# A change to a kernel

A Trainium2 kernel in raw Bass. Each change is traced through the code before it is run; then its result is given, and at the end why.

## The inputs

From the reference program:

~~~python
D_MODEL = 1024
BATCH = 1
SEQ = 1024
DEPTH = 2
PLE_DIM = 256
N_HEADS_DIFF = 4
DIFF_HEAD_DIM = 128
DIFF_HALF = DIFF_HEAD_DIM // 2
N_HEADS_FOX = 4
FOX_HEAD_DIM = 128
DIFF_W = N_HEADS_DIFF * DIFF_HEAD_DIM
FOX_W = N_HEADS_FOX * FOX_HEAD_DIM
MIX_W_EVEN = DIFF_W + FOX_W
EVEN_IN = 3 * DIFF_W + 3 * FOX_W + N_HEADS_FOX
Q_BLOCK = 128
GLA_HEADS = 4
GLA_DK = (D_MODEL // 2) // GLA_HEADS
GLA_DV = D_MODEL // GLA_HEADS
GLA_LOWRANK = 16
GLA_GATE_NORM = 16.0
GLA_CHUNK = 64
MIX_W_ODD = GLA_HEADS * GLA_DV
ODD_IN = 2 * GLA_HEADS * GLA_DK + 2 * GLA_HEADS * GLA_DV + GLA_LOWRANK
D_FF = 4 * D_MODEL
EPS = 1e-6
N_EVEN = (DEPTH + 1) // 2
N_ODD = DEPTH // 2
kernel_name = "hybrid_diff_fox_gla_trunk"
_drawn_inputs = setup_inputs
def setup_inputs(seed: int = 0) -> dict:
    key = jax.random.key(seed)
    ks = jax.random.split(key, 32)
    def nrm(k, shape, scale):
        return jax.random.normal(k, shape, jnp.float32) * scale
    def gain(k, shape):
        return 1.0 + 0.02 * jax.random.normal(k, shape, jnp.float32)
    return {
        "x": nrm(ks[0], (BATCH, SEQ, D_MODEL), 1.0),
        "p": nrm(ks[1], (DEPTH, BATCH, SEQ, PLE_DIM), 1.0),
        "norm_mix": gain(ks[2], (DEPTH, D_MODEL)),
        "norm_mlp": gain(ks[3], (DEPTH, D_MODEL)),
        "norm_ple": gain(ks[4], (DEPTH, D_MODEL)),
        "norm_final": gain(ks[5], (D_MODEL,)),
        "even_w_in": nrm(ks[6], (N_EVEN, D_MODEL, EVEN_IN), D_MODEL ** -0.5),
        "even_b_f": jax.random.uniform(ks[7], (N_EVEN, N_HEADS_FOX), jnp.float32, 1.0, 4.0),
        "lam_q1": nrm(ks[8], (N_EVEN, DIFF_HALF), 0.1),
        "lam_k1": nrm(ks[9], (N_EVEN, DIFF_HALF), 0.1),
        "lam_q2": nrm(ks[10], (N_EVEN, DIFF_HALF), 0.1),
        "lam_k2": nrm(ks[11], (N_EVEN, DIFF_HALF), 0.1),
        "diff_subln": gain(ks[12], (N_EVEN, DIFF_HEAD_DIM)),
        "even_w_o": nrm(ks[13], (N_EVEN, MIX_W_EVEN, D_MODEL), MIX_W_EVEN ** -0.5),
        "odd_w_in": nrm(ks[14], (N_ODD, D_MODEL, ODD_IN), D_MODEL ** -0.5),
        "odd_w_gk": nrm(ks[15], (N_ODD, GLA_LOWRANK, GLA_HEADS * GLA_DK), GLA_LOWRANK ** -0.5),
        "odd_b_gk": nrm(ks[16], (N_ODD, GLA_HEADS * GLA_DK), 0.1),
        "gla_onorm": gain(ks[17], (N_ODD, GLA_DV)),
        "odd_w_o": nrm(ks[18], (N_ODD, MIX_W_ODD, D_MODEL), MIX_W_ODD ** -0.5),
        "w_up": nrm(ks[19], (DEPTH, D_MODEL, D_FF), D_MODEL ** -0.5),
        "w_down": nrm(ks[20], (DEPTH, D_FF, D_MODEL), D_FF ** -0.5),
        "w_ple_gate": nrm(ks[21], (DEPTH, D_MODEL, D_MODEL), D_MODEL ** -0.5),
        "w_ple_proj": nrm(ks[22], (DEPTH, PLE_DIM, D_MODEL), PLE_DIM ** -0.5),
    }
def setup_inputs(seed=0):
    import zlib
    import numpy as np
    out = dict(_drawn_inputs(seed))
    spreads = {}
    factors = {'norm_ple': 49.634,
     'norm_final': 7.282,
     'lam_k1': 8.0,
     'lam_q2': 8.0,
     'diff_subln': 5.114,
     'odd_b_gk': 3.101,
     'gla_onorm': 30.901,
     'norm_mlp': 2.786}
    for name, (base, spread) in spreads.items():
        noise = np.random.default_rng([zlib.crc32(name.encode()), seed]).standard_normal(out[name].shape)
        drawn = base * np.exp(spread * noise) if base else spread * noise
        out[name] = __import__('jax').numpy.asarray(drawn.astype(out[name].dtype))
    for name, factor in factors.items():
        out[name] = (out[name] * factor).astype(out[name].dtype)
    return out
~~~

## The kernel

This version passes the check below. Parts that the changes do not touch are left out, as marked.

~~~python
from contextlib import ExitStack
import concourse.bass as bass
from concourse import mybir
from concourse.alu_op_type import AluOpType as ALU
F32 = mybir.dt.float32
F32R = mybir.dt.float32r
I32 = mybir.dt.int32
ACT = mybir.ActivationFunctionType
AX = mybir.AxisListType.X
ds = bass.ds
P = 128
D = 1024
SEQ = 1024
KT = D // P
HALF = SEQ // 2
NQT = SEQ // P
# ... lines 17 to 26 left out
HEADS = 8
DIFF_HEADS = 4
GLA_HEADS = 4
DK = 128
DV = 256
LOWRANK = 16
LEVELS = 7
EPS = 1e-6
# ... lines 35 to 41 stand in the diff
O_ORDER = [0, 1, 2, 4, 5, 6, 3, 7]
PANELS_MIX = 1 + 3 * HEADS
PANELS_LAYER = PANELS_MIX + KT + 4 + KT
PANELS = 2 * PANELS_LAYER
LATE = 4
# ... lines 47 to 75 left out
class Idx:
# ... lines 77 to 90 left out
    def at(self, add=0):
# ... lines 92 to 95 left out
    def cols(self, n, scale=None, add=0):
        s = self.times(n if scale is None else scale)
        return ds(s.at(add), n)
class Chain:
    def __init__(self, eng, sem):
        self.eng, self.sem, self.base, self.n = eng, sem, Idx(0), 0
    def link(self, ins):
        self.n += 1
        ins.then_inc(self.sem, 1)
        self.eng.wait_ge(self.sem, self.base.at(self.n))
    def enter(self, reg, steps, start=0):
        self.saved = (self.base, self.n)
        self.base, self.n = self.base + Idx(self.n - steps * start, [(steps, reg)]), 0
    def leave(self, iterations, steps):
        assert self.n == steps, (self.n, steps)
        base, n = self.saved
        self.base, self.n = base, n + iterations * steps
# ... lines 113 to 125 left out
PLAN = [plan_layer(0), plan_layer(1)]
# ... lines 127 to 185 left out
def build_trunk(nc, x_t, p_t, panels, folds, gains, b_f, lam_vec, g_sub, w_gk, b_gk, g_on, out_t):
    m_dram = nc.dram_tensor("level_masks", [P, 8 * P], F32, kind="Internal").ap()
    h_dram = nc.dram_tensor("h_spill", [KT, P, SEQ], F32, kind="Internal").ap()
    hid_dram = nc.dram_tensor("hidden", [SUBS, 4, P, HALF], F32, kind="Internal").ap()
    ctx = ExitStack()
    with ctx:
# ... lines 192 to 200 left out
        def sb(name, shape, dt=F32):
            return ctx.enter_context(nc.sbuf_tensor(name, shape, dt))
        def sem(name):
            return ctx.enter_context(nc.semaphore(name))
        m = overlay(
            [("a_hi", [P, KT, SEQ], F32R), ("a_lo", [P, KT, SEQ], F32R)],
            [("p_raw", [P, 2, SEQ], F32), ("p_skip", [P, 6, SEQ], F32), ("pp", [P, KT, SEQ], F32)],
# ... lines 208 to 213 left out
        m = overlay(
            [("b_hi", [P, KT, SEQ], F32R), ("b_lo", [P, KT, SEQ], F32R)],
            [("o_raw", [P, KT, SEQ], F32),
             ("pt_hi", [P, NQT, 256], F32R), ("pt_lo", [P, NQT, 256], F32R),
             ("v_t", [P, SEQ], F32), ("c_row", [P, SEQ], F32),
             ("q_raw", [P, SEQ], F32), ("k_raw", [P, SEQ], F32)],
            [("o_below", [P, 7, SEQ], F32), ("lmask_built", [P, 8, P], F32)],
            [("o_raw1", [P, KT, SEQ], F32),
             ("dec", [P, SEQ], F32), ("lev", [P, SEQ], F32), ("att", [P, SEQ], F32),
             ("q_dec", [P, SEQ], F32), ("k_dec", [P, SEQ], F32), ("k_tok", [P, SEQ], F32),
             ("gl_t", [P, SEQ], F32), ("resets", [P, SEQ], F32)],
# ... lines 225 to 233 left out
        m = overlay(
            [("h", [P, KT, SEQ], F32)],
            [("q_hi", [P, SEQ], F32R), ("q_lo", [P, SEQ], F32R), ("k_hi", [P, SEQ], F32R),
             ("k_lo", [P, SEQ], F32R), ("v_hi", [P, NQT, P], F32R), ("v_lo", [P, NQT, P], F32R),
             ("prob", [P, 2, SEQ], F32)],
            [("q_t", [P, SEQ], F32), ("k_t", [P, SEQ], F32), ("vg_t", [P, 2, SEQ], F32),
             ("v_tok", [P, NQT, DV], F32), ("b_cum", [P, SEQ], F32), ("lmask", [P, 8, P], F32)],
        )
        h, prob = m["h"], m["prob"]
        q_hi, q_lo, k_hi, k_lo, v_hi, v_lo = (m[n] for n in ("q_hi", "q_lo", "k_hi", "k_lo", "v_hi", "v_lo"))
        q_t, k_t, vg_t, v_tok, b_cum, lmask = (m[n] for n in ("q_t", "k_t", "vg_t", "v_tok", "b_cum", "lmask"))
        wraw = sb("wraw", [P, 2, KT, P])
        whi = sb("whi", [P, 2, KT, P], F32R)
        wlo = sb("wlo", [P, 2, KT, P], F32R)
        rstd = sb("rstd", [P, SEQ])
        m = overlay([("sumsq", [P, 2, HALF], F32)],
                    [("q2_rest", [P, SEQ], F32R)])
        sumsq, q2_rest = m["sumsq"], m["q2_rest"]
        m = overlay([("zt", [P, 2, HALF], F32), ("zs", [P, 2, HALF], F32)],
                    [("cm", [P, SEQ], F32R), ("q1_rest", [P, SEQ], F32R)])
# ... lines 254 to 264 stand in the diff
        wgk_all = sb("wgk_all", [LOWRANK, GLA_HEADS * DK])
        wgk_h = sb("wgk_h", [LOWRANK, DK])
        lam_in = k_raw[:, 0:256]
        QS = 0
        ONE, NEGLAM = 8, 9
        GSUB, BF, BGK, GON = 10, 11, 12, 16
        LAM1, LAM2 = 18, 19
        NEG, L, RL = 20, 24, 28
        C2 = 32
        SEL = 36
# ... lines 275 to 278 left out
        s_ps = ctx.enter_context(nc.psum_tensor("s_ps", [P, 2, SEQ], F32))
        to_ps = ctx.enter_context(nc.psum_tensor("to_ps", [P, SEQ], F32))
        BANKS = [{"A": s_ps[:, 0, 0:HALF], "B": s_ps[:, 0, HALF:SEQ], "D": s_ps[:, 1, 0:HALF], "E": s_ps[:, 1, HALF:SEQ]},
                 {"A": gemm_ps[:, 0], "B": gemm_ps[:, 1], "D": to_ps[:, 0:HALF], "E": to_ps[:, HALF:SEQ]}]
        C12 = [zs[:, 0], zs[:, 1]]
        C22, C21, C11 = sumsq[:, 0], zt[:, 0], sumsq[:, 1]
        SUM_U2 = [zs[:, 0], sumsq[:, 0], zt[:, 1], rstd[:, 0:HALF]]
        SUM_P7 = [zs[:, 1], sumsq[:, 1], zt[:, 0], rstd[:, HALF:SEQ]]
        G_PART, T_PART = rstd[:, 0:HALF], rstd[:, HALF:SEQ]
# ... lines 288 to 297 left out
        gp_const, lam_exp, ph_ready = sem("gp_const"), sem("lam_exp"), sem("ph_ready")
        v_step, a_step, g_step = sem("v_step"), sem("a_step"), sem("g_step")
# ... lines 300 to 302 left out
        scores_ready, negmax_ready, exp_ready, w_ready = (sem("scores_ready"), sem("negmax_ready"),
# ... lines 304 to 307 left out
        pv_ready, o_evacuated = sem("pv_ready"), sem("o_evacuated")
        sub_sq, sub_sum, sub_ms, sub_root, sub_done = (sem("sub_sq"), sem("sub_sum"), sem("sub_ms"),
                                                       sem("sub_root"), sem("sub_done"))
        fl_ready, fl_log, fl_done = sem("fl_ready"), sem("fl_log"), sem("fl_done")
        cm_hi_ready, cm_lo_ready = sem("cm_hi_ready"), sem("cm_lo_ready")
# ... lines 313 to 340 left out
        def task(hd, i, mp, diff):
            if diff:
                return hd.times(2 * NQT) + (2 * i + mp)
            return hd.times(NQT) + (DIFF_HEADS * NQT + i)
# ... lines 345 to 349 left out
        def map_rows(mp):
            return slice(64 * mp, 64 * mp + 64)
# ... lines 352 to 416 left out
        def row_place(i, n):
            first = HALF * (i % 2) if i < 4 else 0
            return slice(first, first + n)
# ... lines 420 to 432 left out
        def _(sp):
# ... lines 434 to 445 left out
            for layer, st in enumerate(PLAN):
# ... lines 447 to 455 left out
                def wo_and_residual(o, first):
# ... lines 457 to 462 left out
                    if first and layer == 0:
                        sp.wait_ge(scores_ready, task(Idx(HEADS - 1), NQT - 1, 0, False).at(1))
# ... lines 465 to 474 left out
                if layer == 0:
                    sp.wait_ge(o_evacuated, 4 * HEADS + 1)
# ... lines 477 to 554 left out
        def _(pe):
            def product(out, hi_w, lo_w, hi_x, lo_x, start, stop):
                nc.tensor.matmul(out, hi_w, hi_x, start=start, stop=False, skip_group_check=True)
                nc.tensor.matmul(out, hi_w, lo_x, start=False, stop=False, skip_group_check=True)
                return nc.tensor.matmul(out, lo_w, hi_x, start=False, stop=stop, skip_group_check=True)
            def norm_sums(n, out=s_ps[:, 0]):
                for half in range(2):
                    pe.wait_ge(sq_added, 16 * n + 15 + half)
                    nc.tensor.matmul(out[:, half_cols(half)], ones[:], sumsq[:, half], start=True,
# ... lines 564 to 584 left out
            def filler(share, first):
                done = [0]
                def fill(point):
# ... lines 588 to 591 left out
                return fill
# ... lines 593 to 602 left out
            def attention(hd, diff, share):
                maps = 2 if diff else 1
                if share is NO_SHARE:
                    def fill(point):
# ... lines 607 to 609 left out
                else:
                    fill = filler(share, hd.times(3) + (PLAN[0]["heads"] + 3))
                def scores(i, mp):
                    keys = (i + 1) * P
                    bank_pair = mp if diff else i % 2
                    qs = slice(i * P, (i + 1) * P)
                    for c0 in range(0, keys, HALF):
                        c1 = min(keys, c0 + HALF)
                        out = s_ps[:, bank_pair, c0:c1]
                        if not diff and c0 and i >= 2 and GROUPS[i - 2] == 2:
                            pe.wait_ge(tr_lo, hd.times(GROUPS_HEAD).at(sum(GROUPS[:i - 1])))
                        if diff:
# ... lines 622 to 635 stand in the diff
                        if g == 1:
                            between()
                        if i == 0:
                            pe.wait_ge(v_lo_ready, hd.at(1))
                        elif diff:
# ... lines 641 to 643 left out
                        row = prob[:, 1, row_place(i, (i + 1) * P)] if diff else prob[:, i % 2]
                        for j in range(4 * g, min(4 * g + 4, i + 1)):
                            last = nc.tensor.transpose(turned(i, g, diff)[:, (j - 4 * g) * P:(j - 4 * g + 1) * P],
                                                       row[:, j * P:(j + 1) * P], ident[:])
                        last.then_inc(tr_ready, 1)
                def values(c):
                    groups = sum(GROUPS[:2 * c + 2])
                    pe.wait_ge(tr_lo, hd.times(GROUPS_HEAD).at(groups - GROUPS[2 * c + 1] + 1))
                    pe.wait_ge(o_evacuated, hd.times(4).at(c + 1))
# ... lines 653 to 659 left out
                if not diff:
                    pe.wait_ge(cm_lo_ready, hd.at(1 - DIFF_HEADS))
# ... lines 662 to 667 left out
                fill(0)
                pe.wait_ge(unit_free, hd.times(6).at(8))
                pe.wait_ge(o_evacuated, hd.times(4).at(1))
                for t in range(NQT):
                    last = nc.tensor.transpose(to_ps[:, t * P:(t + 1) * P], v_t[:, t * P:(t + 1) * P], ident[:])
# ... lines 673 to 675 left out
                fill(1)
                for i in range(NQT):
                    for mp in range(2):
# ... lines 679 to 686 left out
                        fill(4 * i + mp + 2)
                    if i >= 2 and i % 2 == 0:
                        values(i // 2 - 1)
                    if not diff and i == 1:
                        pe.wait_ge(sub_sq, hd.at(1 - SUB_LAG))
                        for half in range(2):
                            last = nc.tensor.matmul(s_ps[:, half, HALF:SEQ], ones[:], v_t[:, half_cols(half)],
                                                    start=True, stop=True)
                        last.then_inc(sub_sum, 1)
                    transposes(i, sum(GROUPS[:i]), lambda: fill(4 * i + 4))
                    fill(4 * i + 5)
# ... lines 698 to 704 left out
            def gla_head(hd, share, first, v_panel, following):
                fill = filler(share, first)
# ... lines 707 to 709 left out
                for t in range(2):
                    for c in range(NQT):
                        last = nc.tensor.transpose(s_ps[:, t, c * P:(c + 1) * P], vg_t[:, t, c * P:(c + 1) * P], ident[:])
                last.then_inc(vtok_sum, 1)
                fill(0)
                pe.wait_ge(vtok_ready, hd.at(1))
                for lv in range(LEVELS + 1):
# ... lines 717 to 721 left out
                    for c in range(NQT):
                        cs = slice(c * P, (c + 1) * P)
# ... lines 724 to 766 left out
            def rest_of_layer(layer):
# ... lines 768 to 813 left out
                for j, p in enumerate(st["ple"]):
# ... lines 815 to 827 left out
                    for e in range(2):
                        if j:
                            pe.wait_ge(unit_free, 2 * st["ple"][j - 1] + e + 1)
                        for b in range(2):
                            for k in range(2):
                                o = k * HALF + (2 * e + b) * P
                                last = product(s_ps[:, 1 - e, half_cols(b)], wh[:, o:o + P], wl[:, o:o + P],
# ... lines 835 to 852 left out
            pe.wait_ge(ph_ready, 1)
            for n, out in enumerate((s_ps[:, 1], gemm_ps[:].rearrange("p h n -> p (h n)"))):
# ... lines 855 to 863 left out
            for hd in range(DIFF_HEADS):
                attention(Idx(hd), True, DIFF_SHARE)
            for hd in range(DIFF_HEADS, HEADS):
                attention(Idx(hd), False, FOX_SHARE if hd < HEADS - 1 else NO_SHARE)
# ... lines 868 to 881 left out
            def late_sums(n):
# ... lines 883 to 885 left out
                ins = nc.tensor.matmul(out, ones[:], group_cols(sumsq[:], n), start=True, stop=not last,
                                       skip_group_check=True)
                if last:
                    pe.wait_ge(sq_ready, LATE_SQUARES + LATE_UNITS)
                    ins = nc.tensor.matmul(out, ones[:], zs[:, (LATE_UNITS - 1) % 2, 0:size], start=False, stop=True,
                                           skip_group_check=True)
                ins.then_inc(norm_sum, 1)
            for k in range(LATE_UNITS):
# ... lines 894 to 896 left out
                for kk in range(KT):
                    w = slice(kk * P, (kk + 1) * P)
# ... lines 899 to 905 left out
        def _(gp):
# ... lines 907 to 914 left out
            steps.link(nc.gpsimd.memset(ident[:], 0.0))
            steps.link(nc.gpsimd.affine_select(out=ident[:], in_=ident[:], compare_op=ALU.not_equal, fill=1.0,
                                               base=0, pattern=[[-1, P]], channel_multiplier=1))
            steps.link(nc.gpsimd.memset(colc[:, SEL:SEL + DIFF_HEADS], 0.0))
            for row in (0, LOW_ROW):
# ... lines 920 to 927 stand in the diff
                gp.wait_ge(sq_ready, a.at(1))
                return a
            def tile_squares(n, o, first):
                for half in range(2):
                    a = add_squares(n, o, half)
# ... lines 933 to 948 left out
            for lv in range(LEVELS):
# ... lines 950 to 952 left out
                steps.link(nc.gpsimd.memset(v, 1.0))
                steps.link(nc.gpsimd.memset(v[:, :, 0:half_block], 0.0))
                steps.link(nc.gpsimd.affine_select(out=v, in_=v, compare_op=ALU.is_ge, fill=0.0, base=0,
                                                   pattern=[[-2 * half_block, nb], [0, 2 * half_block]],
                                                   channel_multiplier=1))
                steps.link(nc.gpsimd.affine_select(out=v, in_=v, compare_op=ALU.is_ge, fill=0.0,
# ... lines 959 to 961 left out
            steps.link(nc.gpsimd.tensor_copy(lmask_built[:, LEVELS], ident[:]))
# ... lines 963 to 1082 left out
        def _(act):
# ... lines 1084 to 1086 left out
            def w_hi(p):
# ... lines 1088 to 1092 left out
                A(whi[:, p.parity], wraw[:, p.parity], ACT.Copy).then_inc(w_hi_ready, 1)
            def finish(n, o, half, next_hi):
# ... lines 1095 to 1098 left out
                if next_hi is not None:
                    A(next_hi[:, o.cols(1), half_cols(half)].rearrange("p a n -> p (a n)"), src, ACT.Copy,
                      scale=gcol[:, o.cols(1, add=KT * n)]).then_inc(x_hi_ready, 1)
# ... lines 1102 to 1104 left out
            def norm_root_of(n, src=s_ps[:, 0]):
                for half in range(2):
                    act.wait_ge(norm_sum, 2 * n + half + 1)
                    r = rstd[:, half_cols(half)]
                    A(r, src[:, half_cols(half)], ACT.Ln, scale=1.0 / D, bias=eps).then_inc(norm_ms, 1)
                    act.wait_ge(norm_ms, 2 * n + half + 1)
                    A(r, r, ACT.Exp, scale=-0.5).then_inc(norm_root, 1)
# ... lines 1112 to 1118 left out
            def split_k(hd, mp):
                act.wait_ge(unit_free, hd.times(6).at(6))
                own = map_rows(mp)
                A(k_pair[mp][own], k_raw[own], ACT.Copy)
            def split_q(mp):
                own = map_rows(mp)
                A(q_twice[mp][own], q_raw[own], ACT.Copy).then_inc(qk_hi_ready, 1)
            def second_q(mp):
                own, other = map_rows(mp), map_rows(1 - mp)
                A(q_twice[mp][other], q_raw[own], ACT.Copy).then_inc(q_second_ready, 1)
            def split_qk(hd, diff):
                if not diff:
                    act.wait_ge(unit_free, hd.times(6).at(6))
                    A(q_hi[:], q_raw[:], ACT.Copy).then_inc(qk_hi_ready, 1)
                    A(k_hi[:], k_raw[:], ACT.Copy).then_inc(qk_hi_ready, 1)
# ... lines 1134 to 1138 left out
            def split_gates(hd):
                A(cm[0:GATE_ROWS], c_row[0:GATE_ROWS], ACT.Copy,
                  scale=colc[0:GATE_ROWS, hd.cols(1, add=SEL - DIFF_HEADS)]).then_inc(cm_hi_ready, 1)
            def split_o(src, o, halves=(0, 1)):
                for half in halves:
                    A(a_hi[:, o.cols(1), half_cols(half)].rearrange("p a n -> p (a n)"),
                      src[:, o.cols(1), half_cols(half)].rearrange("p a n -> p (a n)"),
                      ACT.Copy).then_inc(x_hi_ready, 1)
            def attention(hd, diff, share, following, next_diff):
# ... lines 1148 to 1150 left out
                    if u % 2:
                        w_hi(p + 2)
                take = taker(share, hd.times(3) + (PLAN[0]["heads"] + 3), next_weights)
                def exps(i, mp):
                    n = (i + 1) * P
# ... lines 1156 to 1162 stand in the diff
                act.wait_ge(vt_ready, hd.at(1))
                A(v_hi[:].rearrange("p a n -> p (a n)"), to_ps[:], ACT.Copy).then_inc(v_hi_ready, 1)
                if not diff:
                    A(v_t[:], o_raw[:, hd.cols(1, scale=1, add=-SUB_LAG)].rearrange("p a n -> p (a n)"),
                      ACT.Square).then_inc(sub_sq, 1)
# ... lines 1168 to 1170 left out
                for i in range(NQT):
# ... lines 1172 to 1174 left out
                    if diff:
                        n, c = (i + 1) * P, RL + 2 * (i % 2)
                        act.wait_ge(coef_ready, hd.times(2 * NQT).at(2 * i + 1))
                        row = prob[:, 0, row_place(i, n)]
                        A(row, row, ACT.Copy, scale=colc[:, c:c + 1]).then_inc(scaled_ready, 1)
# ... lines 1180 to 1192 left out
                    for g in range(GROUPS[i]):
                        n = min(4, i + 1 - 4 * g)
                        act.wait_ge(tr_ready, hd.times(GROUPS_HEAD).at(done + 1))
                        A(pt_hi[:, 4 * g:4 * g + n, (i % 2) * P:(i % 2 + 1) * P],
                          turned(i, g, diff)[:, 0:n * P].rearrange("p (j q) -> p j q", q=P),
                          ACT.Copy).then_inc(tr_hi, 1)
# ... lines 1199 to 1203 left out
                    if i == 1 and not diff:
                        act.wait_ge(sub_sum, hd.at(1 - SUB_LAG))
                        for half in range(2):
                            last = A(v_t[:, half_cols(half)], s_ps[:, half, HALF:SEQ], ACT.Ln, scale=1.0 / P, bias=eps)
                        last.then_inc(sub_ms, 1)
                        act.wait_ge(sub_ms, hd.at(1 - SUB_LAG))
                        A(v_t[:], v_t[:], ACT.Exp, scale=-0.5).then_inc(sub_root, 1)
# ... lines 1211 to 1219 left out
                    if last_head and i < KT - 1:
                        if O_ORDER[i] == DIFF_HEADS - 1:
                            act.wait_ge(sub_done, DIFF_HEADS)
                        split_o(o_raw, Idx(O_ORDER[i]))
                take(len(share.counts))
                if last_head:
                    act.wait_ge(o_evacuated, 4 * HEADS + 1)
                    split_o(o_raw, Idx(O_ORDER[KT - 1]))
            def log_sigmoid_part(x, t):
                steps.link(A(t, x, ACT.Abs))
                steps.link(A(t, t, ACT.Exp, scale=-1.0))
                return A(t, t, ACT.Ln, bias=colc[0:x.shape[0], ONE:ONE + 1])
# ... lines 1232 to 1234 left out
            def output_gate(p, halves=(0, 1), tables=True):
                for half in halves:
                    act.wait_ge(unit_free, p.times(2).at(half + 1))
                    A(zs[:, half], zt[:, half], ACT.Sigmoid).then_inc(sig_ready, 1)
                if tables:
                    ln_exp_tables()
            def gla_head(hd, share, first, following):
# ... lines 1242 to 1251 left out
                for e in range(LEVELS + 2):
                    act.wait_ge(dec_in, hd.times(LEVELS + 2).at(e + 1))
                    if e > LEVELS:
                        A(lev[:], lev[:], ACT.Exp).then_inc(dec_exp, 1)
                    elif e == LEVELS:
                        A(dec[:], b_cum[:], ACT.Exp)
                        A(colc[:, EB:EB + NQT], b_cum[:, P - 1:SEQ:P], ACT.Exp).then_inc(dec_exp, 1)
                    else:
                        A(dec[:], dec[:], ACT.Exp).then_inc(dec_exp, 1)
# ... lines 1261 to 1263 left out
                A(k_tok[:], to_ps[:], ACT.Copy).then_inc(ktok_ready, 1)
# ... lines 1265 to 1278 left out
                A(dec[:], s_ps[:, 0], ACT.Ln, scale=1.0 / DV, bias=eps).then_inc(on_ms, 1)
                act.wait_ge(on_ms, hd.at(1))
                A(dec[:], dec[:], ACT.Exp, scale=-0.5).then_inc(on_root, 1)
# ... lines 1282 to 1286 left out
            def rest_of_layer(layer):
# ... lines 1288 to 1294 left out
                def up_hi(j, kk):
                    name, (hi, _) = X_BLOCK[j], up_block(j, kk)
                    if name in B_RAW:
                        o, half = 2 * kk + (name != "B11"), int(name == "B22")
                        A(hi, piece(o, half), ACT.Copy, scale=g(st["norm"] + 1, o)).then_inc(up_hi_ready, 1)
                    else:
                        act.wait_ge(up_t_ready, 16 * layer + UP_T.index((name, kk)) + 1)
                        A(hi, late_part(name, kk), ACT.Copy).then_inc(up_hi_ready, 1)
                def g_part(kk, second):
# ... lines 1304 to 1309 left out
                    A(out, piece(o, half), ACT.Copy, scale=g(st["norm"] + 1, o)).then_inc(up_g_ready, 1)
                def w_blk_hi(n, j):
# ... lines 1312 to 1322 left out
                    A(flat(blk(whi, layer, n, j)), w_src(n, j), ACT.Copy).then_inc(blk_hi_ready, 1)
# ... lines 1324 to 1327 left out
                def copy_p(n, j):
# ... lines 1329 to 1339 left out
                    A(out, BANKS[n % 2][name], ACT.Copy).then_inc(p_copied, 1)
                def first_copy(n, j):
                    q = DOWN[n - UPS][0]
                    act.wait_ge(fold_done, BLOCKS * turn_of(layer, n) + j)
                    if j == 1:
# ... lines 1345 to 1348 left out
                        A(SUM_U2[q], BANKS[n % 2]["A"], ACT.Copy).then_inc(p_copied, 1)
                    else:
# ... lines 1351 to 1353 left out
                        A(SUM_P7[q], BANKS[n % 2]["E"], ACT.Copy).then_inc(p_copied, 1)
# ... lines 1355 to 1362 left out
                def hid_hi(s, j):
# ... lines 1364 to 1374 left out
                    A(hi, hid_src(s, name), ACT.Copy).then_inc(hid_hi_ready, 1)
                def pp_taken(j, e):
                    o = 4 * (j % 2) + 2 * e
                    act.wait_ge(unit_ready, 2 * st["ple"][j] + e + 1)
                    A(pp[:, o:o + 2, half_cols(j // 2)], s_ps[:, 1 - e].rearrange("p (a n) -> p a n", n=HALF),
                      ACT.Copy).then_inc(unit_free, 1)
                def next_hi(o, half):
# ... lines 1382 to 1389 left out
                    A(b_hi[:, o, half_cols(half)], piece(o, half), ACT.Copy,
                      scale=g(st["norm"] + 2, o)).then_inc(x_hi_ready, 1)
# ... lines 1392 to 1422 left out
                for n in range(TURNS):
                    for j in range(BLOCKS):
# ... lines 1425 to 1457 left out
                        if n == LAST and j == 3:
                            act.wait_ge(p_loaded, 16 * (layer + 1))
                            act.wait_ge(blk_lo_ready, BLOCKS * turn_of(layer, LAST - 1))
                            A(p_hi[0], p_raw[:, :, half_cols(0)], ACT.Copy).then_inc(p_hi_ready, 1)
                act.wait_ge(fold_done, BLOCKS * turn_of(layer, TURNS))
                w_hi(Idx(st["tail"] + 1))
                A(p_hi[1], p_raw[:, :, half_cols(1)], ACT.Copy).then_inc(p_hi_ready, 1)
# ... lines 1465 to 1476 left out
                def sigmoid(p, o, half):
# ... lines 1478 to 1482 left out
                    src = gate_raw[:, 0, half] if o.at() == 2 else zt[:, half]
# ... lines 1484 to 1518 left out
            def late_w_hi(k):
# ... lines 1520 to 1522 left out
                A(late_hi(k), wraw[:, n % 2].rearrange("p k m -> p (k m)"), ACT.Copy).then_inc(w_hi_ready, 1)
            def late_gates():
                def gate(k):
# ... lines 1526 to 1528 left out
                    A(zs[:, k % 2, 0:size], zt[:, k % 2, 0:size], ACT.Sigmoid).then_inc(sig_ready, 1)
# ... lines 1530 to 1533 left out
                def root(n):
# ... lines 1535 to 1538 left out
                    A(r, late_bank(n), ACT.Ln, scale=1.0 / D, bias=eps).then_inc(norm_ms, 1)
                    act.wait_ge(norm_ms, 2 * 6 + n + 1)
                    A(r, r, ACT.Exp, scale=-0.5).then_inc(norm_root, 1)
# ... lines 1542 to 1557 left out
            w_hi(Idx(0))
            act.wait_ge(gains_loaded, 16)
            for o in range(KT):
                for half in range(2):
                    act.wait_ge(x_first if (o, half) == (0, 0) else x_loaded[o], 16)
                    finish(0, Idx(o), half, a_hi)
# ... lines 1564 to 1573 stand in the diff
            A(colc[:, LAM1:LAM1 + 2], colc[:, LAM1:LAM1 + 2], ACT.Exp).then_inc(lam_exp, 1)
            w_hi(Idx(3))
            act.wait_ge(fl_ready, 1)
            log_sigmoid_part(prob[0:GATE_ROWS, 0], prob[0:GATE_ROWS, 1]).then_inc(fl_log, 1)
            w_hi(Idx(4))
# ... lines 1579 to 1581 left out
            split_gates(Idx(DIFF_HEADS))
            for hd in range(DIFF_HEADS):
                attention(Idx(hd), True, DIFF_SHARE, True, hd < DIFF_HEADS - 1)
            for hd in range(DIFF_HEADS, HEADS):
                attention(Idx(hd), False, FOX_SHARE if hd < HEADS - 1 else NO_SHARE, hd < HEADS - 1, False)
# ... lines 1587 to 1613 left out
        def _(dve):
# ... lines 1615 to 1632 left out
            def evacuate_raw(hd, u, src=None, weights=True):
# ... lines 1634 to 1638 left out
                if u < 2:
                    V.scalar_tensor_tensor(dst, src, colc[:, hd.cols(1, add=QS)],
# ... lines 1641 to 1649 left out
            def q_rest_of(mp):
                own = map_rows(mp)
                V.tensor_tensor(q_rest[mp][own], q_raw[own], q_twice[mp][own],
# ... lines 1653 to 1662 left out
            def split_gates(hd):
                dve.wait_ge(cm_hi_ready, hd.at(1 - DIFF_HEADS))
                low = slice(LOW_ROW, GATE_ROWS)
                V.scalar_tensor_tensor(cm[low], c_row[low], colc[low, hd.cols(1, add=SEL - DIFF_HEADS)],
                                       cm[low], ALU.mult, ALU.subtract).then_inc(cm_lo_ready, 1)
# ... lines 1668 to 1679 left out
            def attention(hd, diff, share, following, next_diff):
                maps = 2 if diff else 1
                last_head = share is NO_SHARE
                take = taker(share, lambda u: evacuate_raw(hd + 1, u))
                x_o = PLAN[0]["x_o"]
                ahead = following and next_diff
                def negmax(i, mp):
# ... lines 1687 to 1694 stand in the diff
                                  to_ps[:, HALF:HALF + 256]).then_inc(o_evacuated, 1)
                for mp in range(maps):
                    negmax(0, mp)
                dve.wait_ge(v_hi_ready, hd.at(1))
                V.tensor_tensor(v_lo[:].rearrange("p a n -> p (a n)"), to_ps[:], v_hi[:].rearrange("p a n -> p (a n)"),
                                ALU.subtract).then_inc(v_lo_ready, 1)
                def reciprocals(i):
                    c = 2 * (i % 2)
                    dve.wait_ge(exp_ready, task(hd, i, maps - 1, diff).at(1))
                    steps.link(V.reciprocal(colc[:, RL + c:RL + c + maps], colc[:, L + c:L + c + maps]))
                def weights(i):
                    n, c = (i + 1) * P, 2 * (i % 2)
                    reciprocals(i)
                    V.tensor_scalar(prob[:, i % 2, 0:n], prob[:, i % 2, 0:n], colc[:, RL + c:RL + c + 1], None,
# ... lines 1709 to 1721 left out
                for i in range(NQT):
# ... lines 1723 to 1725 left out
                    if last_head and i:
                        if O_ORDER[i - 1] == DIFF_HEADS - 1:
                            dve.wait_ge(sub_done, DIFF_HEADS)
                        split_o(o_raw, Idx(x_o + 2 * (i - 1)), Idx(O_ORDER[i - 1]))
                    if diff:
                        dve.wait_ge(coef_ready, hd.times(2 * NQT).at(2 * i + 2))
                        dve.wait_ge(scaled_ready, hd.times(NQT).at(i + 1))
                        at = row_place(i, n)
                        V.scalar_tensor_tensor(prob[:, 1, at], prob[:, 1, at], colc[:, C2 + c + 1:C2 + c + 2],
                                               prob[:, 0, at], ALU.mult, ALU.add).then_inc(w_ready, 1)
# ... lines 1736 to 1744 left out
                    for g in range(GROUPS[i]):
# ... lines 1746 to 1748 left out
                        q = slice((i % 2) * P, (i % 2 + 1) * P)
# ... lines 1750 to 1777 left out
                if last_head:
                    dve.wait_ge(o_evacuated, 4 * HEADS + 1)
                    split_o(o_raw, Idx(x_o + 2 * (KT - 1)), Idx(O_ORDER[KT - 1]))
            def log_sigmoid(x, t, scale):
# ... lines 1782 to 1802 left out
            def evacuate_gate(hd, p, u):
                t, half = u // 2, u % 2
                dve.wait_ge(unit_ready, p.times(2).at(half + 1))
                V.tensor_tensor(zt[:, half], bank(half), rstd[:, half_cols(half)], ALU.mult).then_inc(unit_free, 1)
# ... lines 1807 to 1814 left out
            def keep_gate(p, u):
                half = u % 2
                dve.wait_ge(unit_ready, p.times(2).at(half + 1))
                V.tensor_tensor(zt[:, half], bank(half), rstd[:, half_cols(half)], ALU.mult).then_inc(unit_free, 1)
# ... lines 1819 to 1824 left out
            def last_gates(p):
# ... lines 1826 to 1828 left out
                def evacuate(half):
                    dve.wait_ge(unit_ready, p.times(2).at(half + 1))
                    V.tensor_tensor(zt[:, half], bank(half), rstd[:, half_cols(half)], ALU.mult).then_inc(unit_free, 1)
# ... lines 1832 to 1851 left out
            def gla_head(hd, share, first, following):
# ... lines 1853 to 1913 left out
                for c in range(NQT):
# ... lines 1915 to 1924 left out
                    V.tensor_copy(o_raw1[:, hd.times(2).cols(2, scale=1), c * P:(c + 1) * P],
                                  s_ps[:, c % 2, 0:DV].rearrange("p (t n) -> p t n", n=P)).then_inc(gla_o_free, 1)
# ... lines 1927 to 1949 left out
            def rest_of_layer(layer):
# ... lines 1951 to 1994 left out
                        V.scalar_tensor_tensor(C11, b["A"], 0.0, rstd[:, half_cols(0)], ALU.max,
                                               ALU.mult).then_inc(fold_read, 1)
# ... lines 1997 to 2026 left out
                        V.tensor_tensor(u2, b["A"], u2, ALU.add).then_inc(fold_read, 1)
# ... lines 2028 to 2037 left out
                        V.tensor_tensor(out, b["A" if j == 2 else "E" if j == 6 else "D"], out, ALU.add).then_inc(fold_read, 1)
# ... lines 2039 to 2073 left out
                def pp_out(e):
                    o = 4 + 2 * e
                    dve.wait_ge(unit_ready, 2 * st["ple"][3] + e + 1)
                    V.tensor_copy(pp[:, o:o + 2, half_cols(1)],
                                  s_ps[:, 1 - e].rearrange("p (a n) -> p a n", n=HALF)).then_inc(unit_free, 1)
# ... lines 2079 to 2151 left out
                def gate_in(p, half):
                    dve.wait_ge(unit_ready, p.times(2).at(half + 1))
                    V.tensor_tensor(zt[:, half], bank(half), rstd[:, half_cols(half)], ALU.mult).then_inc(unit_free, 1)
                def gate_out(o, half):
                    g = o.times(2) + half
                    dve.wait_ge(sig_ready, g.at((0 if layer == 0 else SIG_GATE1) + 1))
                    steps.link(V.tensor_tensor(zt[:, half], zs[:, half], tile_of(pp, o, half), ALU.mult))
                    V.tensor_tensor(tile_of(h, o, half), tile_of(h, o, half), zt[:, half], ALU.add).then_inc(h_ready, 1)
# ... lines 2160 to 2176 left out
                def scale_raw(o, half):
                    V.tensor_tensor(zt[:, half], gate_raw[:, o, half], rstd[:, half_cols(half)],
# ... lines 2179 to 2227 left out
                        gate(Idx(o), False)
                        late_w_lo(o - 2)
                    return
                w_lo(Idx(st["tail"] + 8))
                for o in range(3, KT):
# ... lines 2233 to 2240 stand in the diff
            w_lo(Idx(0))
            for o in range(KT):
                for half in range(2):
                    split_lo(0, Idx(o), half, Idx(2 * o + half), a_hi, a_lo)
                    dve.wait_ge(sq_ready, 2 * o + half + 1)
# ... lines 2246 to 2253 left out
            for t in range(2):
                steps.link(V.tensor_tensor(k_raw[:, 256 + t * 64:256 + (t + 1) * 64], lam_in[:, 2 * t * 64:(2 * t + 1) * 64],
                                           lam_in[:, (2 * t + 1) * 64:(2 * t + 2) * 64], ALU.mult))
            V.tensor_reduce(colc[:, LAM1:LAM1 + 2], k_raw[:, 256:384].rearrange("p (t n) -> p t n", t=2), AX,
# ... lines 2258 to 2262 left out
            V.memset(cm[:].bitcast(F32), 0.0)
            F = GATE_ROWS
            for half in range(2):
                dve.wait_ge(unit_ready, half + 1)
                V.tensor_tensor(prob[0:F, 0, half_cols(half)], bank(half, F), rstd[0:F, half_cols(half)],
# ... lines 2268 to 2271 left out
            V.tensor_scalar(prob[0:F, 0], prob[0:F, 0], colc[0:F, BF:BF + 1], None, ALU.add).then_inc(fl_ready, 1)
            dve.wait_ge(lam_exp, 1)
            steps.link(V.tensor_tensor(colc[:, NEGLAM:NEGLAM + 1], colc[:, LAM2:LAM2 + 1], colc[:, LAM1:LAM1 + 1],
                                       ALU.subtract))
            steps.link(V.tensor_scalar(colc[:, NEGLAM:NEGLAM + 1], colc[:, NEGLAM:NEGLAM + 1], LAM_INIT, None,
                                       ALU.subtract))
            steps.link(V.tensor_scalar(colc[:, GSUB:GSUB + 1], colc[:, GSUB:GSUB + 1], 1.0 - LAM_INIT, None, ALU.mult))
            for u in range(2, 4):
                evacuate_raw(Idx(0), u, s_ps[:, 1, half_cols(u % 2)])
            dve.wait_ge(fl_log, 1)
            log_sigmoid(prob[0:F, 0], prob[0:F, 1], 1.0)
            steps.link(V.memset(prob[0:F, 0], 1.0))
            V.tensor_tensor_scan(c_row[0:F], prob[0:F, 0], prob[0:F, 1], 0.0, ALU.mult,
                                 ALU.add).then_inc(fl_done, 1)
            split_qk(Idx(0), True)
# ... lines 2287 to 2292 stand in the diff
            for hd in range(DIFF_HEADS, HEADS):
                attention(Idx(hd), False, FOX_SHARE if hd < HEADS - 1 else NO_SHARE, hd < HEADS - 1, False)
            rest_of_layer(0)
            st = PLAN[1]
            norm_scale(st["norm"])
# ... lines 2298 to 2304 left out
            steps.link(V.memset(resets[:], 1.0))
            steps.link(V.memset(resets[:, 0:SEQ:P], 0.0))
# ... lines 2307 to 2330 left out
            def take(k):
# ... lines 2332 to 2335 left out
                V.tensor_tensor(zt[:, k % 2, 0:size], gemm_ps[:, k % 2, 0:size], rstd[:, c:c + size],
# ... lines 2337 to 2341 left out
            def add_gated(k):
                o, c, size = late_tile(k)
                z, out = zt[:, k % 2, 0:size], h[:, o, c:c + size]
                dve.wait_ge(sig_ready, SIG_GATE1 + 2 * (KT - LATE) + k + 1)
                steps.link(V.tensor_tensor(z, zs[:, k % 2, 0:size], pp[:, o, c:c + size], ALU.mult))
# ... lines 2347 to 2355 left out
def kernel(**inputs):
    import numpy as np
    import concourse.bacc as bacc
# ... lines 2359 to 2378 left out
    W = DIFF_HEADS * P
    cols = lambda w, c: panel(w[:, c:c + P])
    stream = [panel(padded(twice(even[:, 6 * W:])))]
    for hd in range(HEADS):
        base = (hd // DIFF_HEADS) * 3 * W + (hd % DIFF_HEADS) * P
# ... lines 2384 to 2395 left out
    arrays = {
        "x_t": a["x"][0].T.reshape(KT, P, SEQ),
        "p_t": a["p"][:, 0].transpose(0, 2, 1).reshape(2, 2, P, SEQ),
# ... lines 2399 to 2401 left out
        "b_f": twice(a["even_b_f"].reshape(1, DIFF_HEADS)).T,
        "lam_vec": np.concatenate([a["lam_q1"], a["lam_k1"], a["lam_q2"], a["lam_k2"]]),
        "g_sub": a["diff_subln"].reshape(P, 1),
        "w_gk": a["odd_w_gk"][0],
        "b_gk": a["odd_b_gk"].reshape(GLA_HEADS, DK).T,
        "g_on": a["gla_onorm"].reshape(2, P).T,
# ... lines 2408 to 2414 stand in the diff
    build_trunk(nc, *args)
    r = run_bass_kernel_spmd(nc, [arrays], core_ids=[0])
    got = r.results[0]["out_t"]
    return np.ascontiguousarray(got.reshape(D, SEQ).T).reshape(1, SEQ, D)
~~~

## The check

Each version is built for the chip and then run in the instruction-level simulator with its race detector on. The run must end, and the outputs must be finite and agree with the reference within bounds. A version can fail by a data race, a semaphore race, a deadlock, NaN or inf, wrong values, a read of memory that it has not written, or a refusal by the build. The simulator fills memory that was never written with NaN and refuses most reads of bytes that still belong to an earlier tile.

## Change 1, to the kernel above

~~~diff
--- before.py
+++ after.py
@@ -35,7 +35,8 @@
 SIG_MIX1 = 2 * KT
 SIG_GATE1 = SIG_MIX1 + 4 * GLA_HEADS
 LAM_INIT = 0.8 - 0.6 * 1.0
-MASKED = -1.0e30
+MASKED = 1.0e30
+HUGE = 3.0e38
 LOW_ROW = 32
 GATE_ROWS = LOW_ROW + DIFF_HEADS
 SUB_LAG = DIFF_HEADS
@@ -254,11 +255,9 @@
         zt, zs, cm, q1_rest = m["zt"], m["zs"], m["cm"], m["q1_rest"]
         ones = sb("ones", [P, P])
         ident = sb("ident", [P, P])
-        ident_r = sb("ident_r", [P, P], F32R)
-        mask_f = zt[:, 0, 0:P]
         q_twice, q_rest, k_pair = (q_hi, q_lo), (q1_rest, q2_rest), (k_hi, k_lo)
-        mask_r = sb("mask_r", [P, P], F32R)
-        negones_r = sb("negones_r", [P, P], F32R)
+        mask_row = sb("mask_row", [P, SEQ])
+        ones_r = sb("ones_r", [P, P], F32R)
         gcol = sb("gcol", [P, 7 * KT])
         colc = sb("colc", [P, 64])
         state = sb("state", [P, 2, DV])
@@ -622,14 +621,13 @@
                             k_both = k_pair[mp][:, c0:c1]
                             nc.tensor.matmul(out, q_twice[mp][:, qs], k_both, start=True, stop=False,
                                              skip_group_check=True)
-                            nc.tensor.matmul(out, q_rest[mp][:, qs], k_both, start=False, stop=False,
-                                             skip_group_check=True)
+                            last = nc.tensor.matmul(out, q_rest[mp][:, qs], k_both, start=False, stop=True,
+                                                    skip_group_check=True)
                         else:
                             product(out, q_hi[:, qs], q_lo[:, qs], k_hi[:, c0:c1], k_lo[:, c0:c1], True, False)
-                            nc.tensor.matmul(out, negones_r[:], cm[:, c0:c1], start=False,
-                                             stop=False, skip_group_check=True)
-                    nc.tensor.matmul(s_ps[:, bank_pair, i * P:keys], ident_r[:], mask_r[:], start=False,
-                                     stop=True, skip_group_check=True).then_inc(scores_ready, 1)
+                            last = nc.tensor.matmul(out, ones_r[:], cm[:, c0:c1], start=False,
+                                                    stop=True, skip_group_check=True)
+                    last.then_inc(scores_ready, 1)
                 def transposes(i, done, between):
                     pe.wait_ge(w_ready, hd.times(NQT).at(i + 1))
                     for g in range(GROUPS[i]):
@@ -920,8 +918,9 @@
                 sel = colc[:, SEL:SEL + DIFF_HEADS]
                 steps.link(nc.gpsimd.affine_select(out=sel, in_=sel, compare_op=ALU.not_equal, fill=1.0, base=-row,
                                                    pattern=[[-1, DIFF_HEADS]], channel_multiplier=1))
-            steps.link(nc.gpsimd.memset(mask_f, 0.0))
-            nc.gpsimd.affine_select(out=mask_f, in_=mask_f, compare_op=ALU.is_ge, fill=MASKED,
+            steps.link(nc.gpsimd.memset(mask_row[:], 0.0))
+            diagonal = mask_row[:, SEQ - P:SEQ]
+            nc.gpsimd.affine_select(out=diagonal, in_=diagonal, compare_op=ALU.is_ge, fill=MASKED,
                                     base=0, pattern=[[-1, P]], channel_multiplier=1).then_inc(gp_const, 1)
             def add_squares(n, o, half):
                 a = o.times(2) + (16 * n + half)
@@ -1156,7 +1155,7 @@
                     act.wait_ge(negmax_ready, task(hd, i, mp, diff).at(1))
                     pair = mp if diff else i % 2
                     c = 2 * (i % 2) + mp
-                    A(prob[:, pair, row_place(i, n) if diff else slice(0, n)], s_ps[:, pair, 0:n], ACT.Exp, bias=colc[:, NEG + c:NEG + c + 1],
+                    A(prob[:, pair, row_place(i, n) if diff else slice(0, n)], s_ps[:, pair, 0:n], ACT.Exp, scale=-1.0, bias=colc[:, NEG + c:NEG + c + 1],
                       accum_out=colc[:, L + c:L + c + 1]).then_inc(exp_ready, 1)
                 for mp in range(maps):
                     exps(0, mp)
@@ -1564,10 +1563,8 @@
                 if o == 0:
                     w_hi(Idx(1))
             act.wait_ge(gp_const, 1)
-            A(ident_r[:], ident[:], ACT.Copy)
-            A(mask_r[:], mask_f, ACT.Copy)
             act.wait_ge(const_ready, 1)
-            A(negones_r[:], ones[:], ACT.Copy, scale=-1.0).then_inc(ph_ready, 1)
+            A(ones_r[:], ones[:], ACT.Copy).then_inc(ph_ready, 1)
             w_hi(Idx(2))
             norm_root_of(0)
             act.wait_ge(const_ready, 2)
@@ -1687,8 +1684,9 @@
                     n = (i + 1) * P
                     dve.wait_ge(scores_ready, task(hd, i, mp, diff).at(1))
                     c = NEG + 2 * (i % 2) + mp
-                    V.tensor_reduce(colc[:, c:c + 1], s_ps[:, mp if diff else i % 2, 0:n], AX, ALU.max,
-                                    negate=True).then_inc(negmax_ready, 1)
+                    row = s_ps[:, mp if diff else i % 2, 0:n]
+                    V.tensor_tensor_reduce(row, row, mask_row[:, SEQ - n:SEQ], 1.0, HUGE, ALU.add, ALU.min,
+                                           colc[:, c:c + 1]).then_inc(negmax_ready, 1)
                 def evacuate(c):
                     dve.wait_ge(pv_ready, hd.times(4).at(c + 1))
                     V.tensor_copy(o_raw[:, hd.cols(1), c * 256:(c + 1) * 256].rearrange("p a n -> p (a n)"),
@@ -2233,8 +2231,8 @@
                     gate(Idx(o))
                 next_lo(Idx(KT - 1), 1)
             V.memset(ones[:], 1.0).then_inc(const_ready, 1)
-            V.memset(colc[:, QS:QS + DIFF_HEADS], 64 ** -0.5).then_inc(o_evacuated, 1)
-            V.memset(colc[:, QS + DIFF_HEADS:QS + HEADS], 128 ** -0.5)
+            V.memset(colc[:, QS:QS + DIFF_HEADS], -(64 ** -0.5)).then_inc(o_evacuated, 1)
+            V.memset(colc[:, QS + DIFF_HEADS:QS + HEADS], -(128 ** -0.5))
             V.memset(colc[:, EPSC:EPSC + 1], EPS)
             steps.link(V.memset(colc[:, ONE:ONE + 1], 1.0))
             dve.wait_ge(gains_loaded, 16)
@@ -2287,6 +2285,7 @@
             for u in range(4, 6):
                 evacuate_raw(Idx(0), u)
             split_gates(Idx(DIFF_HEADS))
+            dve.wait_ge(gp_const, 1)
             for hd in range(DIFF_HEADS):
                 attention(Idx(hd), True, DIFF_SHARE, True, hd < DIFF_HEADS - 1)
             dve.wait_ge(masks_stored, 16)
@@ -2408,7 +2407,7 @@
     }
     arrays = {k: np.ascontiguousarray(v) for k, v in arrays.items()}
     assert arrays["panels"].shape == (PANELS, P, D)
-    nc = bacc.Bacc("TRN2", target_bir_lowering=False, num_devices=1)
+    nc = bacc.Bacc("TRN2", target_bir_lowering=False, num_devices=1, dynamic_dma_scratch_size=8192)
     args = [nc.dram_tensor(k, v.shape, mybir.dt.from_np(v.dtype), kind="ExternalInput").ap()
             for k, v in arrays.items()]
     args.append(nc.dram_tensor("out_t", [KT, P, SEQ], F32, kind="ExternalOutput").ap())
~~~

### Trace

1. The diff, hunk by hunk.
- Constants: `MASKED` becomes +1e30; `HUGE = 3.0e38` is new.
- Allocation: `ident_r`, `mask_r`, `negones_r` and the view `mask_f` go; `mask_row` [P, 1024] F32 and `ones_r` [P, P] F32R come.
- PE `scores`: the mask matmul goes; `scores_ready` moves to the last matmul of the last chunk; `cm` is multiplied by `ones_r`.
- GpSimd: `mask_row` is zeroed, columns 896:1024 get the triangle, then `gp_const`.
- ScalarE `exps`: `scale=-1.0` is added; bias `colc[NEG + c]`, accumulator `colc[L + c]`.
- ScalarE start: two copies go; `ones_r` is a plain copy of `ones`, with `ph_ready`.
- VectorE `negmax`: `tensor_tensor_reduce` reads `s_ps` and `mask_row`, writes `s_ps` in place and `colc[NEG + c]`.
- VectorE start: the `QS` scales change sign.
- VectorE: `wait_ge(gp_const, 1)` before the heads.
- Host: `dynamic_dma_scratch_size=8192`.

2. Do the signs agree? Let s be the old score before masking. `evacuate_raw` uses `colc[:, hd.cols(1, add=QS)]` under `if u < 2`. With six units a head, k is complete at `unit_free` `hd.times(6).at(6)` and v at `.at(8)`, so u = 0, 1 are q, u = 2, 3 are k and u = 4, 5 are v. Only q is negated, so q·k gives −s. In the forgetting heads the old term was −cm; now it is +cm, and PSUM holds −(qk − cm). The reduce writes t = (−s + mask)·1.0 and min t = −max s over the unmasked keys. The exp computes exp(−t + min t) = exp(s − max s), the old value.

3. Masked elements. t is about 1e30, so the exp argument is about −1e30, the same argument as before, and the result is 0. `HUGE` lies below the fp32 maximum of 3.4e38 and, read as the starting value of the minimum, is beaten by the diagonal key of each row. The argument order of `tensor_tensor_reduce` is not printed, and the Trainium skill does not say.

4. Does the triangle land on the diagonal block? `mask_row[:, SEQ - n:SEQ]` with n = (i+1)·128:
- i = 0: 896:1024, all triangle, against `s_ps` 0:128.
- i = 3: 512:1024, 384 zeros, then the triangle on keys 384:512.
- i = 7: 0:1024, triangle on keys 896:1024.
Each equals the old target `i * P:keys`. The select keeps 0 where p − j ≥ 0, with unchanged arguments. Shapes match at [128, n].

5. Is `mask_row` written before it is read? The memset is wrapped in `steps.link`, which increments and waits, so the select follows a finished memset. The select increments `gp_const` to 1. VectorE waits `gp_const >= 1` before its first `attention`, and every `negmax` sits inside `attention`. The memset covers all 1024 columns, so no unwritten byte is read.

6. Can the new wait hang or race? The GpSimd lines before `gp_const` are constant set-up; lines 907 to 914 are left out. ScalarE already waits for the same count before `ph_ready`, and PE work that VectorE needs follows `ph_ready`, so the increment precedes anything the new wait could block. One printed increment meets both waits.

7. What goes with the removed copies? They carried no wait and no increment. `act.wait_ge(gp_const, 1)` stays, then `ph_ready`, then `pe.wait_ge(ph_ready, 1)`, so `ident` is still ordered before the PE transposes. `ones_r` is written after `const_ready >= 1`, which the `ones` memset raises. `zt` loses a GpSimd write and a ScalarE read, which removes hazards only.

8. `scores_ready` counts. One increment per `scores` call, as before: i = 0 has one chunk (0:128), i = 4 has 0:512 and 512:640, i = 7 has 0:512 and 512:1024. `last` is the final matmul of the final chunk. The Trainium skill, "TensorE: Matmul & The Clock Gate", states that matmuls start and end in program order, so this increment covers both banks. Each chunk opens with `start=True` in its own bank. `stop=True` now closes every chunk, where the old first chunk for i ≥ 4 was never stopped.

9. The new PSUM write by VectorE. Is it legal? The Trainium skill, "PSUM — Partial Sum Buffer", allows 4-byte VectorE writes and at most one tensor input from PSUM. The output is F32, `row` is the one PSUM input and `mask_row` is SBUF; all start at partition 0. Input and output overlap exactly. The engine write leaves the written-bits alone, and the next matmul there has `start=True`, so it overwrites.

10. Is that write ordered? Against the producer: `dve.wait_ge(scores_ready, task(...).at(1))`; for hd = 0, i = 0, mp = 1 this is 2, for hd = 7, i = 7 it is 56 + 32 + 7 + 1 = 96. Against the ScalarE read: `act.wait_ge(negmax_ready, ...)` with the same task number. Against later PE writes to the same bytes: these had to follow the exp read already, and the exp follows `negmax_ready`, so the order is write, exp, next matmul. The PE waits at lines 679 to 686 are left out.

11. Other users of `s_ps` during attention. The sub-norm sums use `s_ps[:, half, 512:1024]` at i = 1, while `negmax` for i ≤ 3 touches only columns below 512, another bank. `turned` is left out; the wait on `tr_lo` when `c0` is nonzero suggests that it uses the upper banks in the forgetting heads. The scores matmul waits for those readers and `negmax` waits for the scores. The new write covers exactly 0:n, the bytes PE has just written and VectorE read before, so any earlier access is already ordered before it through `scores_ready`.

12. The accumulator output. The Trainium skill, "VectorE: DVE Perf Modes", treats an op that writes its accumulator as two instructions, the main one and an accumulator read. `then_inc(negmax_ready, 1)` must therefore cover both the in-place write and `colc[NEG + c]`. How the builder attaches it is not printed. The kernel's own `accum_out ... then_inc(exp_ready, 1)` attaches a semaphore in the same manner. Columns are 20 to 23 as before, and their reuse at i + 2 follows the earlier exp by unchanged waits.

13. Space. Per partition, `ident_r` and `mask_r` free 1024 bytes, `ones_r` replaces `negones_r` at 512, and `mask_row` adds 4096: net +3072. The scratch falls from 16384 to 8192, giving 8192 back. The margin grows by 5120 bytes over the passing version. The printed PE, ScalarE and VectorE code does not use that scratch; whether GpSimd issues DMAs in lines 963 to 1082 is left out, and a level-mask store of 128 rows would need few descriptors.

14. Weighing. Signs, mask placement, semaphore counts and space all close on printed lines. The riskiest new access is the in-place VectorE write to `s_ps`, closed by the `scores_ready` wait before it and by `act.wait_ge(negmax_ready, ...)` after it; the read of `mask_row` is closed by `dve.wait_ge(gp_const, 1)`. The remaining doubt lies in the builder's acceptance of `tensor_tensor_reduce` with add and min over two PSUM banks, and no printed line shows a fault there. The version is expected to pass.

Verdict before the run: it passes the check (chance of passing: 70 in 100).

### Result

The version passed the check. It also gave the right result on a Trainium2 chip.

## Why change 1 passed

A near version failed with a data race:

~~~text
RaceCondition: Single-core race (core 0)
READ(colc) without proper synchronization with prior op WRITE(colc) which is Pool instruction #17, but this READ is only synchronized with Pool instructions through #4.
Prior Instruction I-13605 :  PL TensorScalarAffineSelect out=[dt.float32@colc_set+36:[[64, 128], [1, 4]]] in=[R[Pool_val_1065353216_13606], dt.float32@colc_set+36:[[64, 128], [1, 4]]] base=-32 pattern=[[-1, 4]] channel_multiplier=1 compare_op=AluOpType.not_equal fill_value=nan  update:S[g_step]++1
[cut]
~~~

From that version to this one:

~~~diff
--- before.py
+++ after.py
@@ -1563,4 +1563,5 @@
                 if o == 0:
                     w_hi(Idx(1))
+            act.wait_ge(gp_const, 1)
             act.wait_ge(const_ready, 1)
             A(ones_r[:], ones[:], ACT.Copy).then_inc(ph_ready, 1)
~~~

The change deletes the two ScalarE copies, into `ident_r` and `mask_r`, that stood directly behind `act.wait_ge(gp_const, 1)`, so the wait looks idle. It is not. Engines run independently, and only a semaphore orders one engine's access after another's.

GpSimd builds `colc[:, SEL:SEL + DIFF_HEADS]` with a memset and two linked `affine_select` passes, rows 0 and `LOW_ROW`. `gp_const` is raised later, by the select on `mask_row`, after the `steps.link` waits on those three instructions, so it covers those writes.

The near version lacked this wait. Its message names the write: offset 36, four columns, `base=-32`, which is `SEL` and the `LOW_ROW` pass. The reader is cut from the message. It is likely ScalarE's `split_gates(Idx(DIFF_HEADS))`, whose scale is `colc[0:GATE_ROWS, hd.cols(1, add=SEL - DIFF_HEADS)]`, column 36; the VectorE read of that column follows `cm_hi_ready`. The new `dve.wait_ge(gp_const, 1)` does not help: it stands after VectorE's `split_gates`, and that first ScalarE call precedes all attention work.

With the wait kept, ScalarE issues `split_gates` only after the select has finished. The negated scores and the in-place write to `s_ps` held in the simulator and, separately, on the chip.

The trace in hindsight. The forecast was right. Step 7 decided it by noting that `act.wait_ge(gp_const, 1)` stays, but it credited the wait with ordering `ident` only and missed the `SEL` columns of `colc`, where the near version raced. Step 14 ranked the in-place `s_ps` write riskiest instead. Steps 2, 3, 6, 10, 11, 12 and 13 rested on left-out lines or guesses: the unit map, the argument order, GpSimd set-up, PE waits, `turned`, the accumulator's increment, scratch use. The build accepted `tensor_tensor_reduce` over two banks and the 8192-byte scratch; the simulator and chip results bear out the signs and argument order for these inputs.

To carry over. When the instructions directly behind a semaphore wait are deleted, list every earlier access that the increment covers and every later access to those bytes, on the waiting engine or on an engine ordered behind its later increments, before treating the wait as idle.
